# Joint query/key projection at 512 columns in the attention phase, with its weight-tile and scratch allocation

A Trainium2 kernel in Tile, reviewed for correctness before it was run.

## The reference

~~~python
import math
import jax, jax.numpy as jnp
from jax import lax
import numpy as np
D_MODEL = 1024
BATCH = 1
SEQ = 512
DEPTH = 1
ATTN_HEADS = 8
ATTN_HEAD_DIM = 64
ATTN_QK = ATTN_HEADS * 2 * ATTN_HEAD_DIM
ATTN_V = ATTN_HEADS * 2 * ATTN_HEAD_DIM
Q_BLOCK = 128
REL_BUCKETS = 32
REL_MAX_DIST = 128
SSM_EXPAND = 2
SSM_INNER = SSM_EXPAND * D_MODEL
SSM_HEAD_DIM = 64
SSM_HEADS = SSM_INNER // SSM_HEAD_DIM
SSM_GROUPS = 8
SSM_HEADS_PER_GROUP = SSM_HEADS // SSM_GROUPS
SSM_STATE = 128
SSM_CONV = 4
SSM_CHUNK = 128
SSM_CONV_DIM = SSM_INNER + 2 * SSM_GROUPS * SSM_STATE
FFN_DIM = ((8 * D_MODEL // 3 + 127) // 128) * 128
FFN_CONV = 3
N_BRANCHES = 2
IN_PROJ_SIZES = (ATTN_QK, ATTN_QK, ATTN_V, SSM_INNER, SSM_CONV_DIM, 2 * SSM_HEADS, N_BRANCHES * D_MODEL)
IN_PROJ_DIM = 2 * ATTN_QK + ATTN_V + SSM_INNER + SSM_CONV_DIM + 2 * SSM_HEADS + N_BRANCHES * D_MODEL
RMS_EPS = 1e-6
kernel_name = "hybrid_diffattn_bissd_convglu"
def rms_norm(x, w):
    xf = x.astype(jnp.float32)
    y = xf * lax.rsqrt(jnp.mean(xf * xf, axis=-1, keepdims=True) + RMS_EPS)
    return (y * w.astype(jnp.float32)).astype(x.dtype)
def split_columns(t, sizes):
    idx = np.cumsum(np.array(sizes[:-1])).tolist()
    return jnp.split(t, idx, axis=-1)
def dwconv_centred(u, w, b):
    width = w.shape[0]
    out = lax.conv_general_dilated(
        u, w[:, None, :].astype(u.dtype), window_strides=(1,),
        padding=[(width // 2, width - 1 - width // 2)],
        dimension_numbers=('NWC', 'WIO', 'NWC'), feature_group_count=u.shape[-1])
    return out + b.astype(u.dtype)
def t5_bucket(rel):
    half = REL_BUCKETS // 2
    max_exact = half // 2
    bucket = jnp.where(rel > 0, half, 0)
    n = jnp.abs(rel)
    nf = jnp.maximum(n, 1).astype(jnp.float32)
    large = max_exact + (jnp.log(nf / max_exact) / math.log(REL_MAX_DIST / max_exact)
                         * (half - max_exact)).astype(jnp.int32)
    large = jnp.minimum(large, half - 1)
    return bucket + jnp.where(n < max_exact, n, large)
def diff_attention(q, k, v, q_norm_w, k_norm_w, rel_bias, lam, lambda_init, subln_w):
    b, s, _ = q.shape
    q = rms_norm(q.reshape(b, s, ATTN_HEADS, 2, ATTN_HEAD_DIM), q_norm_w) * (ATTN_HEAD_DIM ** -0.5)
    k = rms_norm(k.reshape(b, s, ATTN_HEADS, 2, ATTN_HEAD_DIM), k_norm_w)
    v = v.reshape(b, s, ATTN_HEADS, 2 * ATTN_HEAD_DIM)
    nblk = s // Q_BLOCK
    q_blocks = jnp.moveaxis(q.reshape(b, nblk, Q_BLOCK, ATTN_HEADS, 2, ATTN_HEAD_DIM), 1, 0)
    kpos = jnp.arange(s, dtype=jnp.int32)
    table = rel_bias.astype(jnp.float32)
    def block(args):
        qb, start = args
        logits = jnp.einsum('bqhmd,bkhmd->bmhqk', qb, k, preferred_element_type=jnp.float32)
        qpos = start + jnp.arange(Q_BLOCK, dtype=jnp.int32)
        bias = table[t5_bucket(kpos[None, :] - qpos[:, None])]
        logits = logits + jnp.transpose(bias, (2, 0, 1))[None, None]
        p = jax.nn.softmax(logits, axis=-1)
        a = p[:, 0] - lam * p[:, 1]
        return jnp.einsum('bhqk,bkhe->bqhe', a.astype(v.dtype), v)
    starts = jnp.arange(nblk, dtype=jnp.int32) * Q_BLOCK
    o = lax.map(block, (q_blocks, starts))
    o = jnp.moveaxis(o, 0, 1).reshape(b, s, ATTN_HEADS, 2 * ATTN_HEAD_DIM)
    o = rms_norm(o, subln_w) * (1.0 - lambda_init)
    return o.reshape(b, s, ATTN_V)
def ssd_scan(xs, dt, a, bm, cm):
    b, s = xs.shape[:2]
    nc = s // SSM_CHUNK
    da = dt * a
    xdt = xs * dt[..., None]
    def to_chunks(t):
        return jnp.moveaxis(t.reshape(b, nc, SSM_CHUNK, *t.shape[2:]), 1, 0)
    mask = jnp.tril(jnp.ones((SSM_CHUNK, SSM_CHUNK), dtype=bool))[None, :, :, None, None]
    def step(state, inp):
        xc, dac, bc, cc = inp
        acs = jnp.cumsum(dac, axis=1)
        seg = acs[:, :, None] - acs[:, None, :]
        decay = jnp.exp(jnp.where(mask, seg, -jnp.inf))
        cb = jnp.einsum('blgn,bsgn->bgls', cc, bc)
        y = jnp.einsum('bgls,blsgr,bsgrp->blgrp', cb, decay, xc)
        y = y + jnp.einsum('blgn,bgrpn,blgr->blgrp', cc, state, jnp.exp(acs))
        to_end = jnp.exp(acs[:, -1:] - acs)
        state = state * jnp.exp(acs[:, -1])[..., None, None] + jnp.einsum('blgn,blgr,blgrp->bgrpn', bc, to_end, xc)
        return state, y
    init = jnp.zeros((b, SSM_GROUPS, SSM_HEADS_PER_GROUP, SSM_HEAD_DIM, SSM_STATE), jnp.float32)
    _, y = lax.scan(step, init, (to_chunks(xdt), to_chunks(da), to_chunks(bm), to_chunks(cm)))
    return jnp.moveaxis(y, 0, 1).reshape(xs.shape)
def bi_ssd(z, xbc, dt_raw, conv_w, conv_b, dt_bias_f, a_log_f, dt_bias_b, a_log_b, d_skip, norm_w):
    b, s, _ = z.shape
    gr = (SSM_GROUPS, SSM_HEADS_PER_GROUP)
    xbc = jax.nn.silu(dwconv_centred(xbc, conv_w, conv_b))
    xs, bm, cm = split_columns(xbc, (SSM_INNER, SSM_GROUPS * SSM_STATE, SSM_GROUPS * SSM_STATE))
    xs = xs.reshape(b, s, *gr, SSM_HEAD_DIM).astype(jnp.float32)
    bm = bm.reshape(b, s, SSM_GROUPS, SSM_STATE).astype(jnp.float32)
    cm = cm.reshape(b, s, SSM_GROUPS, SSM_STATE).astype(jnp.float32)
    dt_raw = dt_raw.astype(jnp.float32)
    dt_f = jax.nn.softplus(dt_raw[..., :SSM_HEADS] + dt_bias_f.astype(jnp.float32)).reshape(b, s, *gr)
    dt_b = jax.nn.softplus(dt_raw[..., SSM_HEADS:] + dt_bias_b.astype(jnp.float32)).reshape(b, s, *gr)
    a_f = -jnp.exp(a_log_f.astype(jnp.float32)).reshape(gr)
    a_b = -jnp.exp(a_log_b.astype(jnp.float32)).reshape(gr)
    y_f = ssd_scan(xs, dt_f, a_f, bm, cm)
    y_b = jnp.flip(ssd_scan(jnp.flip(xs, 1), jnp.flip(dt_b, 1), a_b, jnp.flip(bm, 1), jnp.flip(cm, 1)), 1)
    y = y_f + y_b + d_skip.astype(jnp.float32).reshape(gr)[..., None] * xs
    y = y.reshape(b, s, SSM_INNER) * jax.nn.silu(z.astype(jnp.float32))
    y = rms_norm(y.reshape(b, s, SSM_GROUPS, SSM_INNER // SSM_GROUPS), norm_w.reshape(SSM_GROUPS, -1))
    return y.reshape(b, s, SSM_INNER).astype(z.dtype)
def conv_glu(h, w_up, conv_w, conv_b, w_down):
    u = dwconv_centred(h @ w_up, conv_w, conv_b)
    gate, val = jnp.split(u, 2, axis=-1)
    return (jax.nn.silu(gate) * val) @ w_down
def setup_inputs(seed: int = 0) -> dict:
    key = jax.random.key(seed)
    ks = jax.random.split(key, 32)
    f32 = jnp.float32
    L = DEPTH
    def nrm(k, shape, scale):
        return jax.random.normal(k, shape, f32) * scale
    def gain(k, shape):
        return 1.0 + 0.02 * jax.random.normal(k, shape, f32)
    def dt_bias(k):
        u = jax.random.uniform(k, (L, SSM_HEADS), f32)
        dt = jnp.exp(u * (math.log(0.1) - math.log(0.001)) + math.log(0.001))
        return dt + jnp.log(-jnp.expm1(-dt))
    def a_log(k):
        return jnp.log(jax.random.uniform(k, (L, SSM_HEADS), f32, 1.0, 16.0))
    return {
        "x": jax.random.normal(ks[0], (BATCH, SEQ, D_MODEL), f32),
        "norm1_w": gain(ks[1], (L, D_MODEL)),
        "w_in": nrm(ks[2], (L, D_MODEL, IN_PROJ_DIM), D_MODEL ** -0.5),
        "q_norm_w": gain(ks[3], (L, ATTN_HEAD_DIM)),
        "k_norm_w": gain(ks[4], (L, ATTN_HEAD_DIM)),
        "rel_bias": nrm(ks[5], (REL_BUCKETS, ATTN_HEADS), 0.5),
        "lambda_q1": nrm(ks[6], (L, ATTN_HEAD_DIM), 0.1),
        "lambda_k1": nrm(ks[7], (L, ATTN_HEAD_DIM), 0.1),
        "lambda_q2": nrm(ks[8], (L, ATTN_HEAD_DIM), 0.1),
        "lambda_k2": nrm(ks[9], (L, ATTN_HEAD_DIM), 0.1),
        "subln_w": gain(ks[10], (L, 2 * ATTN_HEAD_DIM)),
        "w_attn_out": nrm(ks[11], (L, ATTN_V, D_MODEL), ATTN_V ** -0.5),
        "ssm_conv_w": nrm(ks[12], (L, SSM_CONV, SSM_CONV_DIM), SSM_CONV ** -0.5),
        "ssm_conv_b": nrm(ks[13], (L, SSM_CONV_DIM), 0.01),
        "dt_bias_f": dt_bias(ks[14]),
        "a_log_f": a_log(ks[15]),
        "dt_bias_b": dt_bias(ks[16]),
        "a_log_b": a_log(ks[17]),
        "d_skip": gain(ks[18], (L, SSM_HEADS)),
        "ssm_norm_w": gain(ks[19], (L, SSM_INNER)),
        "w_ssm_out": nrm(ks[20], (L, SSM_INNER, D_MODEL), SSM_INNER ** -0.5),
        "w_out": nrm(ks[21], (L, D_MODEL, D_MODEL), D_MODEL ** -0.5),
        "norm2_w": gain(ks[22], (L, D_MODEL)),
        "w_ffn_up": nrm(ks[23], (L, D_MODEL, 2 * FFN_DIM), D_MODEL ** -0.5),
        "ffn_conv_w": nrm(ks[24], (L, FFN_CONV, 2 * FFN_DIM), FFN_CONV ** -0.5),
        "ffn_conv_b": nrm(ks[25], (L, 2 * FFN_DIM), 0.01),
        "w_ffn_down": nrm(ks[26], (L, FFN_DIM, D_MODEL), FFN_DIM ** -0.5),
    }
def reference(x, norm1_w, w_in, q_norm_w, k_norm_w, rel_bias, lambda_q1, lambda_k1, lambda_q2, lambda_k2,
              subln_w, w_attn_out, ssm_conv_w, ssm_conv_b, dt_bias_f, a_log_f, dt_bias_b, a_log_b, d_skip,
              ssm_norm_w, w_ssm_out, w_out, norm2_w, w_ffn_up, ffn_conv_w, ffn_conv_b, w_ffn_down):
    for layer in range(DEPTH):
        lambda_init = 0.8 - 0.6 * math.exp(-0.3 * layer)
        h = rms_norm(x, norm1_w[layer])
        proj = h @ w_in[layer]
        q, k, v, z, xbc, dt_raw, gate_logits = split_columns(proj, IN_PROJ_SIZES)
        lam = (jnp.exp(jnp.sum(lambda_q1[layer].astype(jnp.float32) * lambda_k1[layer].astype(jnp.float32)))
               - jnp.exp(jnp.sum(lambda_q2[layer].astype(jnp.float32) * lambda_k2[layer].astype(jnp.float32)))
               + lambda_init)
        attn = diff_attention(q, k, v, q_norm_w[layer], k_norm_w[layer], rel_bias, lam, lambda_init,
                              subln_w[layer]) @ w_attn_out[layer]
        ssd = bi_ssd(z, xbc, dt_raw, ssm_conv_w[layer], ssm_conv_b[layer], dt_bias_f[layer], a_log_f[layer],
                     dt_bias_b[layer], a_log_b[layer], d_skip[layer], ssm_norm_w[layer]) @ w_ssm_out[layer]
        gate_attn, gate_ssd = jnp.split(gate_logits, N_BRANCHES, axis=-1)
        mixed = jax.nn.sigmoid(gate_attn) * attn + jax.nn.sigmoid(gate_ssd) * ssd
        x = x + mixed @ w_out[layer]
        x = x + conv_glu(rms_norm(x, norm2_w[layer]), w_ffn_up[layer], ffn_conv_w[layer], ffn_conv_b[layer],
                         w_ffn_down[layer])
    return x
_drawn_inputs = setup_inputs
def setup_inputs(seed=0):
    import zlib
    import numpy as np
    out = dict(_drawn_inputs(seed))
    spreads = {}
    factors = {'q_norm_w': 6.171,
     'k_norm_w': 7.848,
     'lambda_q1': 5.342,
     'lambda_k2': 8.0,
     'subln_w': 6.313,
     'ssm_conv_b': 7.442,
     'd_skip': 8.0,
     'ssm_norm_w': 5.791,
     'norm2_w': 4.326,
     'ffn_conv_b': 8.0}
    for name, (base, spread) in spreads.items():
        noise = np.random.default_rng([zlib.crc32(name.encode()), seed]).standard_normal(out[name].shape)
        drawn = base * np.exp(spread * noise) if base else spread * noise
        out[name] = __import__('jax').numpy.asarray(drawn.astype(out[name].dtype))
    for name, factor in factors.items():
        out[name] = (out[name] * factor).astype(out[name].dtype)
    return out
~~~

## The kernel before

This version passed the check below.

Parts that the change does not touch are left out, as marked.

~~~python
from contextlib import ExitStack
import concourse.bass as bass
import concourse.tile as tile
from concourse import mybir
from concourse.masks import make_identity
from concourse._compat import with_exitstack
F32 = mybir.dt.float32
F32R = mybir.dt.float32r
I32 = mybir.dt.int32
AF = mybir.ActivationFunctionType
ALU = mybir.AluOpType
AX = mybir.AxisListType
ADD, SUB, MUL, MAX, MIN = ALU.add, ALU.subtract, ALU.mult, ALU.max, ALU.min
P = 128
T = 512
D = 1024
NT = T // P
KD = D // P
HEADS = 8
GROUPS = 8
GH = 4
FFN = 2816
NF = FFN // P
EPS = 1e-6
LAMBDA_INIT = 0.2
CW = 256
HW = 512
C_Q, C_K, C_V, C_Z, C_X, C_B, C_C, C_DT, C_GA, C_GS = (
    0, 1024, 2048, 3072, 5120, 7168, 8192, 9216, 9280, 10304)
O_CW = 0
O_CB = O_CW + 4 * 32
O_SN = O_CB + 32
O_FW = O_SN + 16
O_FB = O_FW + 3 * 2 * NF
O_QN = O_FB + 2 * NF
O_KN = O_QN + 1
O_SUB = O_KN + 1
N_PP = O_SUB + 1
@with_exitstack
def hybrid_block_kernel(ctx: ExitStack, tc, x, w_in, w_attn, w_ssm, w_out, w_up, w_down,
                        pp_d, nw_d, rows_d, hd_d, relb_d, onehot_d, out, dbg=None):
    nc = tc.nc
    PS = bass.MemoryType.PSUM
    def pool(name, side="left", **kw):
        return tc.tile_pool(name=name, bufs=1, side=side, **kw)
    cpool = ctx.enter_context(pool("consts"))
    wpool = ctx.enter_context(pool("weights"))
    yopool = ctx.enter_context(pool("yo"))
    dram = ctx.enter_context(tc.tile_pool(name="dram", bufs=1, space=bass.MemoryType.DRAM))
    hstack = ExitStack()
    hpool = hstack.enter_context(pool("hbig"))
    V, A, G, PE, SY = nc.vector, nc.scalar, nc.gpsimd, nc.tensor, nc.sync
# ... lines 53 to 59 left out
    def open_banks(name, **banks):
        phase["stack"] = ExitStack()
        phase["pool"] = phase["stack"].enter_context(
            tc.tile_pool(name=name, bufs=1, space=PS, reuse_waits="tile"))
        phase["banks"] = banks
    def bank(tag):
        if tag not in phase["banks"]:
            tag = "t"
        return phase["pool"].tile([P, 512], F32, tag=tag, bufs=phase["banks"][tag], name=nm(tag))
    open_banks("psum1", mm=2, lg=4, t=2)
    ident = cpool.tile([P, P], F32, name="ident")
    make_identity(nc, ident)
    pp = cpool.tile([P, N_PP], F32, name="pp")
    small = cpool
    half_neg = cpool.tile([P, 16], F32, name="half_neg")
    G.memset(half_neg, -0.5)
    def rstd_of(ssq, k, n):
        v = small.tile([P, k], F32, tag=f"rsv{k}", bufs=2, name=nm("rsv"))
        y = small.tile([P, k], F32, tag=f"rsy{k}", bufs=3, name=nm("rsy"))
        G.tensor_scalar(v, ssq, 1.0 / n, EPS, MUL, ADD)
        G.tensor_tensor(y, v, half_neg[:, :k], ALU.pow)
        return y
    def rstd_newton(ssq, k, n):
        v = small.tile([P, k], F32, tag=f"rsv{k}", bufs=2, name=nm("rsv"))
        y = small.tile([P, k], F32, tag=f"rsy{k}", bufs=3, name=nm("rsy"))
        t = small.tile([P, k], F32, tag=f"rst{k}", bufs=2, name=nm("rst"))
        V.tensor_scalar(v, ssq, 1.0 / n, EPS, MUL, ADD)
        V.tensor_scalar(y.bitcast(I32), v.bitcast(I32), -0.5, float(0x5F3759DF), MUL, ADD)
        V.tensor_scalar(v, v, -0.5, None, MUL)
        for _ in range(3):
            V.tensor_tensor(t, y, y, MUL)
            V.tensor_tensor(t, t, v, MUL)
            V.scalar_tensor_tensor(y, t, 1.5, y, ADD, MUL)
        return y
    def wtile(tag, shape, dt, bufs):
        t = wpool.tile([P, 4 * CW], dt, tag=tag, bufs=bufs, name=nm(tag))
        n = shape[0] * shape[1]
        return t[:, :n].rearrange("p (k c) -> p k c", c=shape[1])
    def load_raw(srcs, k0, nk):
        raw = wtile("raw", (nk, sum(s.shape[-1] for s in srcs)), F32, 3)
        c0 = 0
        for s in srcs:
            n = s.shape[-1]
            SY.dma_start(raw[:, :, c0:c0 + n], s[:, k0:k0 + nk, :])
            c0 += n
        return raw
    class RowChunk:
        def __init__(self, srcs, nk=KD, cw=CW, share=(), between=None):
            hk = 4 * CW // cw
            self.hk, self.parts = hk, []
            for k0 in range(0, nk, hk):
                n = min(hk, nk - k0)
                raw = load_raw(srcs, k0, n)
                if between and not k0:
                    between()
                hi, lo = wtile("whi", (n, cw), F32R, 3), wtile("wlo", (n, cw), F32R, 3)
                A.copy(hi, raw)
                (G if k0 in share else V).tensor_tensor(lo, raw, f(hi), SUB)
                self.parts.append((hi, lo))
        def h(self, kt):
            return self.parts[kt // self.hk][0][:, kt % self.hk, :]
        def l(self, kt):
            return self.parts[kt // self.hk][1][:, kt % self.hk, :]
    class ColChunk:
        def __init__(self, srcs, nk=KD):
            raws = [(k0, min(4, nk - k0), load_raw(srcs, k0, min(4, nk - k0))) for k0 in range(0, nk, 4)]
            self.parts = []
            for j in range(2):
                hi, lo = wtile("whi", (nk, P), F32R, 3), wtile("wlo", (nk, P), F32R, 3)
                for k0, n, raw in raws:
                    src = raw[:, :, j * P:(j + 1) * P]
                    A.copy(hi[:, k0:k0 + n, :], src)
                    V.tensor_tensor(lo[:, k0:k0 + n, :], src, f(hi[:, k0:k0 + n, :]), SUB)
                self.parts.append((hi, lo))
        def h(self, j, kt):
            return self.parts[j][0][:, kt, :]
        def l(self, j, kt):
            return self.parts[j][1][:, kt, :]
    def wview(w):
        return w.rearrange("(kt p) c -> p kt c", p=P)
    w_in_v, w_attn_v, w_ssm_v, w_out_v, w_up_v, w_down_v = map(
        wview, (w_in, w_attn, w_ssm, w_out, w_up, w_down))
    def wcols(v, c0, n=CW):
        return v[:, :, c0:c0 + n]
    class Split:
        def __init__(self, his, los, per):
            self.per, self.hi, self.lo = per, his, los
        def h(self, kt, t0=0, n=T):
            return self.hi[kt // self.per][:, kt % self.per, t0:t0 + n]
        def l(self, kt, t0=0, n=T):
            return self.lo[kt // self.per][:, kt % self.per, t0:t0 + n]
    def mm3(ps, lhi, llo, rhi, rlo, first, last):
        PE.matmul(ps, lhsT=lhi, rhs=rhi, start=first, stop=False)
        PE.matmul(ps, lhsT=lhi, rhs=rlo, start=False, stop=False)
        PE.matmul(ps, lhsT=llo, rhs=rhi, start=False, stop=last)
    def feat(w, j, act, nk=KD, k0=0):
        return last_of(feat_steps(w, j, act, nk, k0))
    def feat_steps(w, j, act, nk=KD, k0=0):
        ps = bank("mm")
        for kt in range(nk):
            mm3(ps, w.h(j, kt), w.l(j, kt), act.h(k0 + kt), act.l(k0 + kt), kt == 0, kt == nk - 1)
            yield 0.64
        return ps
    def feat2(w, j, act, nk=KD):
        ps = bank("mm")
        for t0, n in ((0, T - P), (T - P, P)):
            for kt in range(nk):
                mm3(ps[:, t0:t0 + n], w.h(j, kt), w.l(j, kt), act.h(kt, t0, n), act.l(kt, t0, n),
                    kt == 0, kt == nk - 1)
        return ps
    def token(w, act, tb, nk=KD):
        return last_of(token_steps(w, act, tb, nk))
    def token_steps(w, act, tb, nk=KD):
        ps = bank("mm")[:, :CW]
        for kt in range(nk):
            mm3(ps, act.h(kt, tb * P, P), act.l(kt, tb * P, P), w.h(kt), w.l(kt), kt == 0, kt == nk - 1)
            yield 0.32
        return ps
    def mk_h():
        return hpool.tile([P, 4, T], F32R, tag="h", bufs=4, name=nm("h"))
    def mk_yo():
        return yopool.tile([P, 2, T], F32R, tag="yo", bufs=8, name=nm("yo"))
    def mk_yb(tag="yb"):
        return yopool.tile([P, 2, T], F32, tag=tag, bufs={"yb": 4, "yo": 8}[tag], name=nm("yb"))
    def norm_transpose(xw, xsrc, rstd, nrow, dst, tb):
        for q in range(2):
            c = slice(q * 512, (q + 1) * 512)
            V.scalar_tensor_tensor(xw[:, c], xsrc[:, c], rstd, nrow[q], MUL, MUL)
            ps = bank(("tq", "ta")[q])
            for i in range(4):
                PE.transpose(ps[:, i * P:(i + 1) * P], xw[:, (4 * q + i) * P:(4 * q + i + 1) * P], ident)
            per = dst.per
            for b in range(4 // per):
                kt = 4 * q + b * per
                src = ps[:, b * per * P:(b + 1) * per * P].rearrange("p (k t) -> p k t", t=P)
                hi = dst.hi[kt // per][:, kt % per:kt % per + per, tb * P:(tb + 1) * P]
                lo = dst.lo[kt // per][:, kt % per:kt % per + per, tb * P:(tb + 1) * P]
                A.copy(hi, src)
                V.tensor_tensor(lo, src, f(hi), SUB)
    HALVES = (slice(0, 512), slice(512, 1024))
    def run(gen):
        for _ in gen:
            pass
    def last_of(gen):
        while True:
            try:
                next(gen)
            except StopIteration as e:
                return e.value
    def weave(main, fill, ratio):
        owed = 0.0
        for _ in main:
            owed += ratio
            while owed >= 1.0:
                owed -= 1.0
                next(fill, None)
        run(fill)
    def chain(*gens):
        for g in gens:
            yield from g
    def wide(tag="yb"):
        return mk_yb(tag).rearrange("p a t -> p (a t)")
    warm = cpool.tile([P, 1], F32, name="warm")
    G.memset(warm, 0.0)
    A.activation(warm, warm, AF.Exp)
    hT = Split([mk_h(), mk_h()], [mk_h(), mk_h()], 4)
    xt = [wide() for _ in range(NT)]
    tabD = dram.tile([HEADS, 1024], F32, name="tabD")
# ... lines 228 to 230 left out
    for _ in range(2):
        ps = bank("mm")
        for i in range(4):
            PE.transpose(ps[:, i * P:(i + 1) * P], ident, ident)
    one1 = cpool.tile([1, P], F32, name="one1")
    G.memset(one1, 1.0)
    n1row = [bank("lg") for _ in range(2)]
    for q in range(2):
        PE.matmul(n1row[q], lhsT=one1, rhs=n1r[:, q * 512:(q + 1) * 512], start=True, stop=True)
    def norm1(tb):
        sq = wide("yo")
        ss = small.tile([P, 1], F32, tag="ss", bufs=2, name=nm("ss"))
        if tb == 0:
            s2 = small.tile([P, 2], F32, tag="ss2", bufs=2, name=nm("ss2"))
            A.activation(sq[:, HALVES[0]], xt[0][:, HALVES[0]], AF.Square, accum_out=s2[:, 0:1])
            V.tensor_tensor_reduce(sq[:, HALVES[1]], xt[0][:, HALVES[1]], xt[0][:, HALVES[1]], 1.0, 0.0,
                                   MUL, ADD, s2[:, 1:2])
            G.tensor_tensor(ss, s2[:, 0:1], s2[:, 1:2], ADD)
        else:
            A.activation(sq, xt[tb], AF.Square, accum_out=ss)
        norm_transpose(xt[tb], xt[tb], rstd_of(ss, 1, D), n1row, hT, tb)
    def col(i):
        return pp[:, i:i + 1]
    rows = cpool.tile([P, 4 * 64 + 32], F32, name="rows")
    nlam = cpool.tile([P, 1], F32, name="nlam")
    acsD = dram.tile([GROUPS, GH, 2, T], F32, name="acsD")
    eacsD = dram.tile([GROUPS, GH, 2, T], F32, name="eacsD")
    mixD = dram.tile([KD, P, T], F32, name="mixD")
    dtk = cpool.tile([P, NT, 64], F32, name="dtk")
    acs = cpool.tile([P, NT, 64], F32, name="acs")
    dskip = cpool.tile([P, 2 * GROUPS], F32, name="dskip")
    ones = cpool.tile([P, P], F32, name="ones")
    eps = cpool.tile([P, 1], F32, name="eps")
    elast = cpool.tile([P, NT, 64], F32, name="elast")
    wst = cpool.tile([P, NT, 64], F32, name="wst")
    hd = cpool.tile([64, 2], F32, name="hd")
    na = cpool.tile([64, 1], F32, name="na")
    def table(sp):
        def big():
            return sp.tile([P, NT, CW], F32, tag="v", bufs=2, name=nm("tab")).rearrange("p t c -> p (t c)")
        oh, tb_sb = big()[:32], big()[:HEADS]
        SY.dma_start(oh, onehot_d)
        rb = sp.tile([32, HEADS], F32, name="rb")
        SY.dma_start(rb, relb_d)
        for q in range(2):
            ps = bank("lg")
            PE.matmul(ps[:HEADS, :], lhsT=rb, rhs=oh[:, q * 512:(q + 1) * 512], start=True, stop=True)
            A.activation(tb_sb[:, q * 512:(q + 1) * 512], ps[:HEADS, :], AF.Copy, scale=-1.0)
        SY.dma_start(tabD, tb_sb)
    def parameters(sp):
# ... lines 281 to 287 left out
        pr = sp.tile([P, 2, 64], F32, name="pr")
        lv = rows[:, 0:256].rearrange("p (a b d) -> p a b d", a=2, b=2)
        G.tensor_tensor(pr, lv[:, :, 0, :], lv[:, :, 1, :], MUL)
        ls = sp.tile([P, 2], F32, name="ls")
        V.tensor_reduce(ls, pr, AX.X, ADD)
        A.activation(ls, ls, AF.Exp)
        V.tensor_tensor(nlam, ls[:, 1:2], ls[:, 0:1], SUB)
        V.tensor_scalar(nlam, nlam, -LAMBDA_INIT, None, ADD)
        G.tensor_scalar(pp[:, O_CW:O_SN], pp[:, O_CW:O_SN], 0.5, None, MUL)
        for w in range(3):
            c = O_FW + w * 2 * NF
            G.tensor_scalar(pp[:, c:c + NF], pp[:, c:c + NF], 0.5, None, MUL)
        G.tensor_scalar(pp[:, O_FB:O_FB + NF], pp[:, O_FB:O_FB + NF], 0.5, None, MUL)
        G.tensor_scalar(pp[:, O_QN:O_QN + 1], pp[:, O_QN:O_QN + 1], -0.125, None, MUL)
        G.tensor_scalar(pp[:, O_SUB:O_SUB + 1], pp[:, O_SUB:O_SUB + 1], 1.0 - LAMBDA_INIT, None, MUL)
    def gate_of(dst, ps):
        A.activation(dst, ps, AF.Tanh, scale=0.5)
    o_hi, o_lo = [], []
    gate_a = [None] * 4
    def dt_part(ap):
        wdt = ColChunk([wcols(w_in_v, C_DT, CW)])
        ps = yield from feat_steps(wdt, 0, hT)
        big = [wide("yo") for _ in range(3)]
        halves = [b[:, i:i + T] for b in big for i in (0, T)]
        xx, u, t, t2, p_ = (h[:64] for h in halves[:5])
        V.tensor_scalar(xx, ps[:64, :], hd[:, 0:1], None, ADD)
        A.activation(u, xx, AF.Abs)
        A.activation(u, u, AF.Exp, scale=-1.0)
        V.tensor_scalar(t, u, 2.0, None, ADD)
        for c in range(NT):
            V.reciprocal(t2[:, c * P:(c + 1) * P], t[:, c * P:(c + 1) * P])
# ... lines 319 to 323 left out
        V.scalar_tensor_tensor(p_, p_, 1.0, t, ADD, MUL)
        V.tensor_scalar(xx, xx, 0.0, None, MAX)
        V.scalar_tensor_tensor(p_, p_, 2.0, xx, MUL, ADD)
        A.activation(na, hd[:, 1:2], AF.Exp)
        V.tensor_scalar(na, na, -1.0, None, MUL)
        dtf, da, one, acf = p_, u, t, t2
        V.tensor_scalar(da, dtf, na, None, MUL)
        G.memset(one, 1.0)
        G.memset(one[:, 0:T:P], 0.0)
# ... lines 333 to 335 left out
        for src, dst in ((acf, acsD), (xx, eacsD)):
            for d in range(2):
                SY.dma_start(dst.rearrange("g h d l -> d (g h) l")[d], src[d * 32:(d + 1) * 32])
        yield None
        for src, dst in ((dtf, dtk), (acf, acs)):
            ps = bank("tq")
            for c in range(NT):
                PE.transpose(ps[:, c * 64:(c + 1) * 64], src[:, c * P:(c + 1) * P], ident[:64, :64])
            V.tensor_copy(dst.rearrange("p c h -> p (c h)"), ps[:, :256])
        sel = halves[5][:, :2 * P].rearrange("p (d l) -> p d l", d=2)
        G.memset(sel, 1.0)
        for d, row in ((0, P - 1), (1, 0)):
            G.affine_select(out=sel[:, d, :], in_=sel[:, d, :], pattern=[[0, P]], compare_op=ALU.is_equal,
                            fill=0.0, base=-row, channel_multiplier=1)
        yield None
        ps = bank("tq")
        psv = ps[:, :256].rearrange("p (c h) -> p c h", h=64)
        for d in range(2):
            for c in range(NT):
                PE.matmul(psv[:, c, d * 32:(d + 1) * 32], lhsT=sel[:, d, :], rhs=acs[:, c, d * 32:(d + 1) * 32],
                          start=True, stop=True)
        A.activation(elast, psv, AF.Exp)
        V.tensor_tensor(wst, psv, acs, SUB)
        A.activation(wst, wst, AF.Exp)
        V.tensor_tensor(wst, wst, dtk, MUL)
        V.tensor_scalar(dtk, dtk, 1.0e-37, None, MAX)
        A.activation(dtk, dtk, AF.Ln)
        V.tensor_tensor(acs, dtk, acs, SUB)
    with pool("attn", side="right", reuse_waits="tile") as ap:
        pairs, v_done = {}, set()
        def project(hp, w=None):
            ssq = ap.tile([P, 2, 16], F32, tag="ssq", bufs=2, name=nm("ssq"))
            qk = []
            for i, c0 in enumerate((C_Q, C_K)):
                if i or w is None:
                    w = RowChunk([wcols(w_in_v, c0 + hp * CW)])
                qt = ap.tile([P, NT, CW], F32, tag="qk", bufs=4, name=nm("qk"))
                qk.append(qt)
                for tb in range(NT):
                    ps = yield from token_steps(w, hT, tb)
                    A.copy(qt[:, tb, :], ps)
                    sq = ap.tile([P, CW], F32, tag="sq", bufs=2, name=nm("sq"))
                    A.activation(sq, ps, AF.Square)
                    V.tensor_reduce(ssq[:, i, tb * 4:(tb + 1) * 4],
                                    sq.rearrange("p (m d) -> p m d", d=64), AX.X, ADD)
                    yield 0.0
                r = rstd_of(ssq[:, i, :], 16, 64)
                v3 = qt.rearrange("p t (m d) -> p (t m) d", d=64)
                V.tensor_tensor(v3, v3, r.unsqueeze(2).broadcast_to([P, 16, 64]), MUL)
            w = RowChunk([wcols(w_in_v, C_V + hp * CW)])
            vt = ap.tile([P, NT, CW], F32, tag="v", bufs=2, name=nm("v"))
            pairs[hp] = (qk, vt)
            for tb in range(NT):
                ps = yield from token_steps(w, hT, tb)
                A.copy(vt[:, tb, :], ps)
                yield 0.0
            v_done.add(hp)
        def head_prep(h, i, parts):
            qk, _ = pairs[h // 2]
            ps = bank("tq")
            hh = h % 2
            for tb in range(NT):
                PE.transpose(ps[:, tb * P:(tb + 1) * P], qk[i][:, tb, hh * P:(hh + 1) * P], ident)
            hi = ap.tile([P, T], F32R, tag="qkh", bufs=4, name=nm("qkh"))
            lo = ap.tile([P, T], F32R, tag="qkl", bufs=4, name=nm("qkl"))
            hv_, lv_ = (hi[:, ::-1], lo[:, ::-1]) if i == 0 else (hi, lo)
            w = col((O_QN, O_KN)[i])
            A.activation(hv_, ps, AF.Copy, scale=w)
            V.scalar_tensor_tensor(lv_, ps, w, f(hv_), MUL, SUB)
            parts.append((hi, lo))
        def head_start(h):
            bias = ap.tile([P, 896], F32, tag="bias", bufs=2, name=nm("bias"))
            SY.dma_start(bias, bass.AP(tensor=tabD.tensor, offset=tabD.offset + h * 1024, ap=[[1, P], [1, 896]]))
            osb = ap.tile([P, NT, P], F32, tag="osb", bufs=2, name=nm("osb"))
            oss = ap.tile([P, NT], F32, tag="oss", bufs=2, name=nm("oss"))
            return bias, [], osb, oss
        probs, attT = {}, {}
        def logits(h, qb0, state):
            (qh, ql), (kh, kl) = state[1]
            lgs = [[bank("lg") for _ in range(2)] for _ in range(2)]
            for qb in (qb0, qb0 + 1):
                qs = slice(qb * P, (qb + 1) * P)
                for i, (a, b) in enumerate(((qh, kh), (qh, kl), (ql, kh))):
                    for m in range(2):
                        mp = slice(m * 64, m * 64 + 64)
                        PE.matmul(lgs[qb - qb0][m], lhsT=a[mp, qs], rhs=b[mp, :], start=(i == 0), stop=(i == 2))
            for qb in (qb0, qb0 + 1):
                softmaxes(h, qb, state, lgs[qb - qb0])
        def softmaxes(h, qb, state, lgs):
            bias = state[0]
            mn, sm, rs = (ap.tile([P, 2], F32, tag=t, bufs=6, name=nm(t)) for t in ("mn", "smx", "rs"))
            pe = []
            for m in range(2):
                ps = lgs[m]
                lg = ap.tile([P, T], F32, tag="lg", bufs=10, name=nm("lg"))
                V.tensor_tensor_reduce(lg, ps, bias[:, qb * P:qb * P + T], 1.0, 3.0e38, ADD, MIN, mn[:, m:m + 1])
                pe.append(lg)
            for m in range(2):
                A.activation(pe[m], pe[m], AF.Exp, scale=-1.0, bias=mn[:, m:m + 1], accum_out=sm[:, m:m + 1])
# ... lines 435 to 439 left out
        def prob_transpose(h, qb):
            ps = bank("ta")
            for kb in range(NT):
                PE.transpose(ps[:, kb * P:(kb + 1) * P], probs[h, qb][:, kb * P:(kb + 1) * P], ident)
            attT[h, qb] = at = ap.tile([P, T], F32, tag="at", bufs=2, name=nm("at"))
            A.copy(at, ps)
        def times_v(h, qb, state):
            _, _, osb, oss = state
            vt, hh, at = pairs[h // 2][1], h % 2, attT[h, qb]
            po = bank("av")[:, :P]
            for kb in range(NT):
                PE.matmul(po, lhsT=at[:, kb * P:(kb + 1) * P], rhs=vt[:, kb, hh * P:(hh + 1) * P],
                          start=(kb == 0), stop=(kb == NT - 1))
            V.tensor_copy(osb[:, qb, :], po)
            sq = ap.tile([P, P], F32, tag="osq", bufs=2, name=nm("osq"))
            A.activation(sq, po, AF.Square, accum_out=oss[:, qb:qb + 1])
        def head_end(h, state):
            _, _, osb, oss = state
            hh = h % 2
            if hh == 0:
                o_hi.append(mk_yo())
                o_lo.append(mk_yo())
            r = rstd_of(oss, NT, P)
            V.tensor_tensor(osb, osb, r.unsqueeze(2).broadcast_to([P, NT, P]), MUL)
            ps = bank("tq")
            for tb in range(NT):
                PE.transpose(ps[:, tb * P:(tb + 1) * P], osb[:, tb, :], ident)
            hi, lo = o_hi[-1][:, hh, ::-1], o_lo[-1][:, hh, ::-1]
            A.activation(hi, ps, AF.Copy, scale=col(O_SUB))
            V.scalar_tensor_tensor(lo, ps, col(O_SUB), f(hi), MUL, SUB)
        def attend(fill):
            STAGES = {"av": 0.86, "tr": 0.43, "qk": 1.95, "end": 0.43, "prep": 0.43}
            NEVER, SLOT, HOLD = 1.0e9, 1.5, 2.5
# ... lines 473 to 475 left out
            def after(stage, i, lag):
                return 0.0 if i < 0 else done[stage, i] + lag if (stage, i) in done else NEVER
            def when(stage):
                i = nxt[stage]
                if stage == "prep":
                    h = i // 2
                    if h == HEADS:
                        return NEVER
                    return max(normed.get(h // 2, NEVER), after("qk", 2 * h - 2, 0.0), after("end", h - 2, 0.0),
                               after("prep", i - 1, SLOT), after("end", nxt["end"] - 1, SLOT))
                if stage == "end":
                    if i == HEADS:
                        return NEVER
                    return max(after("av", NT * i + NT - 1, 7.5), after("prep", nxt["prep"] - 1, SLOT))
                if stage == "qk":
                    if i == HEADS * NT // 2:
                        return NEVER
                    return max(after("prep", i // 2 * 2 + 1, 2.2), after("qk", i - 1, 6.0),
                               after("tr", 2 * i - NT + 1, 0.0))
                if i == HEADS * NT:
                    return NEVER
                if stage == "tr":
                    return max(after("qk", i // 2, (11.0, 14.0)[i % 2]), after("tr", i - 1, 2.0))
                if i // (2 * NT) not in v_done:
                    return NEVER
                return max(after("tr", i, 4.2), after("av", i - 1, 1.2))
            def emit(stage):
                i = nxt[stage]
                h, qb = divmod(2 * i if stage == "qk" else i, NT)
                if stage == "prep":
                    if i % 2 == 0:
                        states[i // 2] = head_start(i // 2)
                    head_prep(i // 2, i % 2, states[i // 2][1])
                elif stage == "qk":
                    logits(h, qb, states[h])
                elif stage == "tr":
                    prob_transpose(h, qb)
                elif stage == "av":
                    times_v(h, qb, states[h])
                else:
                    head_end(i, states[i])
                nxt[stage] += 1
            while nxt["end"] < HEADS:
                for hp in pairs:
                    normed.setdefault(hp, clock + 7.0)
                ready = {stage: max(when(stage), 0.0 if stage == "qk" else used[-2] + HOLD) for stage in STAGES}
                stage = next((x for x in STAGES if ready[x] <= clock), None)
                if stage:
                    emit(stage)
                    clock += STAGES[stage]
                    done[stage, nxt[stage] - 1] = clock
                    if stage != "qk":
                        used.append(clock)
                    continue
                step = next(fill, None)
                clock = min(ready.values()) if step is None else clock + step
            run(fill)
        def dt_mixed(fill, dt, lag):
            owed = lag
            for step in fill:
                yield step
                owed += step
                if owed < lag:
                    continue
                owed = 0.0
                for step in dt:
                    if step is None:
                        break
                    yield step
            run(dt)
        def gate_attn():
            for cb in range(4):
                w = ColChunk([wcols(w_in_v, C_GA + cb * CW)])
                gate_a[cb] = mk_yb()
                for j in range(2):
                    ps = yield from feat_steps(w, j, hT)
                    gate_of(gate_a[cb][:, j, :], ps)
                    yield 0.0
        norm1(0)
        def load_x(tb):
            SY.dma_start(xt[tb], x[tb * P:(tb + 1) * P, :])
        first = project(0, RowChunk([wcols(w_in_v, C_Q)], share=(0,), between=lambda: load_x(1)))
        for tb in range(2, NT):
            load_x(tb)
# ... lines 560 to 564 left out
        parameters(ap)
        with tc.manual_schedule(engines={mybir.EngineType.PE}):
            attend(chain(first, dt_mixed(project(1), dt_part(ap), 15.0), project(2), project(3), gate_attn()))
    phase["stack"].close()
    open_banks("psum2", mm=3, lg=3, t=2)
    ctx.enter_context(phase["stack"])
    def attn_out():
        oT = Split(o_hi, o_lo, 2)
        for cb in range(4):
            w = ColChunk([wcols(w_attn_v, cb * CW)])
            for j in range(2):
                ps = feat(w, j, oT)
                g = gate_a[cb][:, j, :]
                V.scalar_tensor_tensor(g, g, 1.0, ps, ADD, MUL)
                SY.dma_start(mixD[2 * cb + j], g)
                yield
    y_hi, y_lo = [], []
    S_acc, gate_s = [None] * 4, [None] * 4
    with pool("ssd", side="right", reuse_waits="tile") as ap:
        ctxs = {}
        def conv_silu(ps, ct, tag, bufs):
            a = ap.tile([P, T], F32, tag=tag, bufs=bufs, name=nm(tag))
# ... lines 587 to 590 left out
            th = ap.tile([P, T], F32, tag="th", bufs=2, name=nm("th"))
# ... lines 592 to 594 left out
        def ssd_prep(g):
            w = ColChunk([wcols(w_in_v, C_B + g * P, P), wcols(w_in_v, C_C + g * P, P)])
            BT = conv_silu(feat(w, 0, hT), 16 + g, "bc", 4)
            yield
            CT = conv_silu(feat(w, 1, hT), 24 + g, "bc", 4)
            yield
            btok = ap.tile([P, NT, P], F32, tag="btok", bufs=2, name=nm("btok"))
            ps = bank("t")
            for c in range(NT):
                PE.transpose(ps[:, c * P:(c + 1) * P], BT[:, c * P:(c + 1) * P], ident)
            A.copy(btok.rearrange("p c n -> p (c n)"), ps)
            cb = ap.tile([P, NT, P], F32, tag="cb", bufs=2, name=nm("cb"))
            ps = bank("t")
            for c in range(NT):
                PE.matmul(ps[:, c * P:(c + 1) * P], lhsT=BT[:, c * P:(c + 1) * P], rhs=CT[:, c * P:(c + 1) * P],
                          start=True, stop=True)
            A.copy(cb.rearrange("p c l -> p (c l)"), ps)
            w = ColChunk([wcols(w_in_v, C_X + g * CW)])
            xf = []
            for j in range(2):
                xf.append(conv_silu(feat(w, j, hT), 2 * g + j, "xf", 4))
                yield
            xtok = ap.tile([P, NT, CW], F32, tag="xtok", bufs=2, name=nm("xtok"))
            for c2 in range(2):
                ps = bank("t")
                for ci in range(2):
                    for j in range(2):
                        c = 2 * c2 + ci
                        PE.transpose(ps[:, (2 * ci + j) * P:(2 * ci + j + 1) * P], xf[j][:, c * P:(c + 1) * P], ident)
                A.copy(xtok[:, 2 * c2:2 * c2 + 2, :].rearrange("p c n -> p (c n)"), ps)
            w = ColChunk([wcols(w_in_v, C_Z + g * CW)])
            sz = []
            for j in range(2):
                ps = feat(w, j, hT)
                sz.append(ap.tile([P, T], F32, tag="sz", bufs=4, name=nm("sz")))
                A.activation(sz[j], ps, AF.Tanh, scale=0.5)
                V.scalar_tensor_tensor(sz[j], sz[j], 1.0, ps, ADD, MUL)
                yield
            ctxs[g] = (CT, btok, cb, xtok, xf, sz)
        decays, grown = {}, {}
        def decay(p):
# ... lines 636 to 638 left out
            X = grown[p] = ap.tile([P, 2, T], F32, tag="X", bufs=2, name=nm("X"))
            for i in range(2):
                h = 2 * j + i
                E = decays[p, i] = ap.tile([P, 2, T], F32, tag="E", bufs=4, name=nm("E"))
# ... lines 643 to 654 left out
        def ssd_group(g):
            CT, btok, cb, xtok, xf, sz = ctxs[g]
            h0 = g * GH
            S = ap.tile([P, 6, CW], F32, tag="S", bufs=1, name=nm("S"))
# ... lines 659 to 662 left out
            def contribution(c, dirs):
                xw = ap.tile([P, 2, CW], F32, tag="xw", bufs=2, name=nm("xw"))
                for i, d in enumerate(dirs):
                    G.tensor_tensor(heads(xw[:, i, :]), heads(xtok[:, c, :]),
                                    hv(wst, c, d).unsqueeze(2).broadcast_to([P, GH, 64]), MUL)
                ps = bank("t")
                n = len(dirs) * CW
                PE.matmul(ps[:, :n], lhsT=btok[:, c, :], rhs=xw.rearrange("p d q -> p (d q)")[:, :n],
                          start=True, stop=True)
                return ps
# ... lines 673 to 677 left out
            ps = contribution(0, (0,))
            A.copy(S[:, 1, :], ps[:, :CW])
            ps = contribution(3, (1,))
            A.copy(S[:, 4, :], ps[:, :CW])
            ps = contribution(1, (0, 1))
            carry(S[:, 3, :], S[:, 1, :], 1, 0, ps[:, :CW])
            A.copy(S[:, 0, :], ps[:, CW:])
            ps = contribution(2, (0, 1))
            carry(S[:, 5, :], S[:, 3, :], 2, 0, ps[:, :CW])
            carry(S[:, 2, :], S[:, 4, :], 2, 1, ps[:, CW:])
            e = hv(elast, 1, 1)
            for h in range(GH):
                s = slice(h * 64, (h + 1) * 64)
                V.scalar_tensor_tensor(S[:, 0, s], S[:, 2, s], e[:, h:h + 1], S[:, 0, s], MUL, ADD)
            yield
            sqs = []
            for j in range(2):
                p = 2 * g + j
                Ws = [decays.pop((p, i))[:, 0, :] for i in range(2)]
                X = grown.pop(p)
# ... lines 698 to 717 left out
                sq = ap.tile([P, T], F32, tag="ysq", bufs=2, name=nm("ysq"))
# ... lines 719 to 736 left out
            yield
        def ssm_out(q, finish=None):
            act = Split(y_hi[2 * q:2 * q + 2], y_lo[2 * q:2 * q + 2], 2)
            for cb in range(4):
# ... lines 741 to 773 left out
        def base(kt):
            m = ap.tile([P, T], F32, tag="th", bufs=2, name=nm("mixa"))
# ... lines 776 to 790 left out
    with pool("norm2", side="right", reuse_waits="tile") as sp:
        wo = []
        for hf in range(2):
            for k0 in range(0, KD, 2):
                raw = load_raw([wcols(w_out_v, hf * HW, HW)], k0, 2)
                hi = sp.tile([P, 2, HW], F32R, name=nm("woh"))
                lo = sp.tile([P, 2, HW], F32R, name=nm("wol"))
# ... lines 798 to 800 left out
        n2row = sp.tile([P, D], F32, name="n2row")
# ... lines 802 to 805 left out
        for tb in range(NT):
            ss2 = small.tile([P, 2], F32, tag="ss2", bufs=2, name=nm("ss2"))
            sq = sp.tile([P, D], F32, tag="sq", bufs=2, name=nm("sq"))
# ... lines 809 to 817 left out
            ss = small.tile([P, 1], F32, tag="ss", bufs=2, name=nm("ss"))
            V.tensor_tensor(ss, ss2[:, 0:1], ss2[:, 1:2], ADD)
            norm_transpose(sq, x2[tb], rstd_of(ss, 1, D), [n2row[:, c] for c in HALVES], h2, tb)
    hstack.close()
    apool = ctx.enter_context(pool("act", reuse_waits="tile"))
    fpool = ctx.enter_context(pool("ffn", side="right", reuse_waits="tile"))
    def mk_act():
        return apool.tile([P, 2, T], F32R, tag="act", bufs=NF, name=nm("act"))
    act = Split([mk_act() for _ in range(NF // 2)], [mk_act() for _ in range(NF // 2)], 2)
    def conv3(ps, ct, tag):
        a = fpool.tile([P, T], F32, tag=tag, bufs=2, name=nm(tag))
# ... lines 829 to 832 left out
    for cb in range(NF // 2):
        wg = ColChunk([wcols(w_up_v, cb * CW)])
        gates = []
        for j in range(2):
            a = conv3((feat2 if cb == j == 0 else feat)(wg, j, h2), 2 * cb + j, "ga")
            th = fpool.tile([P, T], F32, tag="th", bufs=2, name=nm("th"))
# ... lines 839 to 894 left out
def _build(arrays):
    import concourse.bacc as _bacc
    nc = _bacc.Bacc("TRN2", target_bir_lowering=False, num_devices=1)
    args = [nc.dram_tensor(n, a.shape, mybir.dt.from_np(a.dtype), kind="ExternalInput").ap()
            for n, a in arrays.items()]
    o = nc.dram_tensor("out_dram", (T, D), F32, kind="ExternalOutput").ap()
# ... lines 901 to 911 left out
~~~

## The change

For head pairs 1 to 3 the query and key projections are fused into one pass. Each activation block is the stationary operand of one pass that streams 512 weight columns into a full PSUM bank, in place of two passes of 256 columns. The weights then come in four K slices of two: three use the existing weight buffers, and the fourth borrows two "yb" slots that are free until the attention gates are made. Squares, their reductions and the PSUM copies are widened to match, and the key normalisation moves to the vector-engine Newton routine so that the two rsqrt chains do not queue on one engine.

~~~diff
--- before.py
+++ after.py
@@ -103,17 +103,20 @@
             SY.dma_start(raw[:, :, c0:c0 + n], s[:, k0:k0 + nk, :])
             c0 += n
         return raw
     class RowChunk:
-        def __init__(self, srcs, nk=KD, cw=CW, share=(), between=None):
+        def __init__(self, srcs, nk=KD, cw=CW, share=(), between=None, spare=None):
             hk = 4 * CW // cw
             self.hk, self.parts = hk, []
             for k0 in range(0, nk, hk):
                 n = min(hk, nk - k0)
                 raw = load_raw(srcs, k0, n)
                 if between and not k0:
                     between()
-                hi, lo = wtile("whi", (n, cw), F32R, 3), wtile("wlo", (n, cw), F32R, 3)
+                if spare and k0 + hk >= nk:
+                    hi, lo = spare((n, cw)), spare((n, cw))
+                else:
+                    hi, lo = wtile("whi", (n, cw), F32R, 3), wtile("wlo", (n, cw), F32R, 3)
                 A.copy(hi, raw)
                 (G if k0 in share else V).tensor_tensor(lo, raw, f(hi), SUB)
                 self.parts.append((hi, lo))
         def h(self, kt):
@@ -168,18 +171,21 @@
                     kt == 0, kt == nk - 1)
         return ps
     def token(w, act, tb, nk=KD):
         return last_of(token_steps(w, act, tb, nk))
-    def token_steps(w, act, tb, nk=KD):
-        ps = bank("mm")[:, :CW]
+    def token_steps(w, act, tb, nk=KD, cw=CW):
+        ps = bank("mm")[:, :cw]
         for kt in range(nk):
             mm3(ps, act.h(kt, tb * P, P), act.l(kt, tb * P, P), w.h(kt), w.l(kt), kt == 0, kt == nk - 1)
-            yield 0.32
+            yield 0.32 * cw / CW
         return ps
     def mk_h():
         return hpool.tile([P, 4, T], F32R, tag="h", bufs=4, name=nm("h"))
     def mk_yo():
         return yopool.tile([P, 2, T], F32R, tag="yo", bufs=8, name=nm("yo"))
+    def spare_tile(shape):
+        t = yopool.tile([P, 2, T], F32R, tag="yb", bufs=4, name=nm("yw"))
+        return t.rearrange("p a t -> p (a t)").rearrange("p (k c) -> p k c", c=shape[1])
     def mk_yb(tag="yb"):
         return yopool.tile([P, 2, T], F32, tag=tag, bufs={"yb": 4, "yo": 8}[tag], name=nm("yb"))
     def norm_transpose(xw, xsrc, rstd, nrow, dst, tb):
         for q in range(2):
@@ -364,25 +370,28 @@
     with pool("attn", side="right", reuse_waits="tile") as ap:
         pairs, v_done = {}, set()
         def project(hp, w=None):
             ssq = ap.tile([P, 2, 16], F32, tag="ssq", bufs=2, name=nm("ssq"))
-            qk = []
-            for i, c0 in enumerate((C_Q, C_K)):
-                if i or w is None:
-                    w = RowChunk([wcols(w_in_v, c0 + hp * CW)])
-                qt = ap.tile([P, NT, CW], F32, tag="qk", bufs=4, name=nm("qk"))
-                qk.append(qt)
+            qk = ap.tile([P, 2, NT, CW], F32, tag="qk", bufs=2, name=nm("qk"))
+            cols_ = [wcols(w_in_v, c0 + hp * CW) for c0 in (C_Q, C_K)]
+            for parts in ((0,), (1,)) if hp == 0 else ((0, 1),):
+                i0, n = parts[0], len(parts)
+                if parts == (0, 1):
+                    w = RowChunk(cols_, cw=2 * CW, spare=spare_tile)
+                elif i0:
+                    w = RowChunk(cols_[1:])
                 for tb in range(NT):
-                    ps = yield from token_steps(w, hT, tb)
-                    A.copy(qt[:, tb, :], ps)
-                    sq = ap.tile([P, CW], F32, tag="sq", bufs=2, name=nm("sq"))
+                    ps = yield from token_steps(w, hT, tb, cw=n * CW)
+                    A.copy(qk[:, i0:i0 + n, tb, :], ps.rearrange("p (i c) -> p i c", i=n))
+                    sq = ap.tile([P, 2 * CW], F32, tag="sq", bufs=2, name=nm("sq"))[:, :n * CW]
                     A.activation(sq, ps, AF.Square)
-                    V.tensor_reduce(ssq[:, i, tb * 4:(tb + 1) * 4],
-                                    sq.rearrange("p (m d) -> p m d", d=64), AX.X, ADD)
+                    V.tensor_reduce(ssq[:, i0:i0 + n, tb * 4:(tb + 1) * 4],
+                                    sq.rearrange("p (i m d) -> p i m d", i=n, d=64), AX.X, ADD)
                     yield 0.0
-                r = rstd_of(ssq[:, i, :], 16, 64)
-                v3 = qt.rearrange("p t (m d) -> p (t m) d", d=64)
-                V.tensor_tensor(v3, v3, r.unsqueeze(2).broadcast_to([P, 16, 64]), MUL)
+                for i in parts:
+                    r = (rstd_of if i == i0 else rstd_newton)(ssq[:, i, :], 16, 64)
+                    v3 = qk[:, i].rearrange("p t (m d) -> p (t m) d", d=64)
+                    V.tensor_tensor(v3, v3, r.unsqueeze(2).broadcast_to([P, 16, 64]), MUL)
             w = RowChunk([wcols(w_in_v, C_V + hp * CW)])
             vt = ap.tile([P, NT, CW], F32, tag="v", bufs=2, name=nm("v"))
             pairs[hp] = (qk, vt)
             for tb in range(NT):
@@ -394,9 +403,9 @@
             qk, _ = pairs[h // 2]
             ps = bank("tq")
             hh = h % 2
             for tb in range(NT):
-                PE.transpose(ps[:, tb * P:(tb + 1) * P], qk[i][:, tb, hh * P:(hh + 1) * P], ident)
+                PE.transpose(ps[:, tb * P:(tb + 1) * P], qk[:, i, tb, hh * P:(hh + 1) * P], ident)
             hi = ap.tile([P, T], F32R, tag="qkh", bufs=4, name=nm("qkh"))
             lo = ap.tile([P, T], F32R, tag="qkl", bufs=4, name=nm("qkl"))
             hv_, lv_ = (hi[:, ::-1], lo[:, ::-1]) if i == 0 else (hi, lo)
             w = col((O_QN, O_KN)[i])
~~~

## The check

The check is the build for the chip, then a run in the instruction-level simulator with its race detector on. The run must end, and the outputs must be finite and agree with the reference within bounds. The ways it can end:

A. it passes
B. a data race: two accesses to the same memory (SBUF, PSUM or DRAM) that nothing orders, a PSUM bank conflict among them
C. a semaphore race: a wait that different increments can meet, or an increment or clear that is not ordered with a wait and can change what the wait sees
D. deadlock or hang: instructions wait on each other for ever, whether the build finds the cycle, the simulator stops, or the run times out
E. NaN or inf turns up in an output or on the way
F. wrong values: finite, but they differ from the reference by more than the check allows
G. a read of memory that was never written or still holds another tile's data, or an access out of bounds
H. the build refuses the kernel: no space, an operand or instruction that the hardware rules do not allow, or a check of the builder such as low-precision accumulation
I. the chip stops the program with an error

## The review, before the run

**Weight slots `whi`/`wlo`, three buffers each. This is the riskiest place.**
- With `cw=2 * CW`, `hk = 4 * CW // cw` is 2. The loop over `k0` therefore runs for 0, 2, 4 and 6.
- `if spare and k0 + hk >= nk` holds only at `k0 = 6`. Slices 0, 2 and 4 take three `whi` and three `wlo` tiles, which is every slot of both tags.
- In the old code a Q chunk had `hk = 4` and two slices, so one slot of each tag stayed free.

**Who else asks for these slots while the chunk is live.**
- The fill is `dt_mixed(project(1), dt_part(ap), 15.0)`, which starts with `owed = lag`.
- The first step of `project(1)` comes after its chunk is created and after the three matmuls of `tb=0, kt=0`. At that point `owed` is 15.64, so `dt` starts at once.
- `dt_part` opens with `wdt = ColChunk(...)`, whose part 0 needs one `whi` and one `wlo`. It then emits all eight K steps of `feat_steps(wdt, 0, hT)`. `dt_mixed` returns to `project(1)` only at the first `yield None`.

**PE order.** This all runs under `tc.manual_schedule(engines={mybir.EngineType.PE})`, so PE keeps the written order: QK `tb=0, kt=0`, then the dt matmuls, then the rest of QK.
- The first dt matmul needs `wdt` part 0 to be written.
- That write needs a `whi` slot, so one of the three QK slices must be released.
- Each QK slice is read again for `tb` 1 to 3, and those matmuls sit behind the dt matmul on PE.
- This is a closed cycle. No reordering on ACT, DVE or the DMA queue breaks it.

**Why the old version passed.** Q slice 0, Q slice 1 and dt part 0 made exactly three. Dt part 1 waited for a slot too, but part 0's slot comes free after the dt matmuls, which come before the rest of Q on PE. The new demand is four against three, and the spare tiles cover only the fourth QK slice.

**`yb` slots: safe.** `xt` uses all four and is read by `norm1` and `norm_transpose` before the pair-1 chunk. Pairs 1, 2 and 3 take two each, and pair 3 reuses slots whose readers come earlier in PE order. `gate_a` takes four after that. The F32R and F32 tiles have the same 4 KiB size.

**Pairs 2 and 3: safe alone.** The V chunk before them and the V chunk after them wait only on matmuls that are earlier on PE.

**PSUM: safe.** `bank("mm")[:, :cw]` is 512 fp32 columns, exactly the one-bank limit that the Trainium skill's PSUM page gives. The open QK accumulation and the dt accumulation use the two separate `mm` banks.

**Shapes: safe.**
- `qk[:, i0:i0 + n, tb, :]` is `[P, n, 256]` and matches the rearranged `ps`.
- The reduction takes `[P, n, 4, 64]` to `[P, n, 4]`.
- `qk[:, i]` merges `(t m)` with a uniform stride of 64.
- `head_prep` uses the new index order.
- For pair 0, `w` is replaced by `RowChunk(cols_[1:])` on the second trip.

**Buffer reuse: safe.** `qk` has two buffers of 8 KiB in place of four of 4 KiB. It still holds two pairs.

**Numerics: safe.** `rstd_newton` does three Newton steps on mean square plus EPS. The per-column accumulation order is unchanged.

**SBUF space: tight.** `sq` grows by 2 KiB in total. Weights, `yo` and `hbig` hold 116 KiB. The attention pool holds about 81 KiB and the visible constants about 9 KiB. That is near 206 KiB against the roughly 208 KiB that the Trainium skill's SBUF page calls usable. Hidden lines could tip it.

The place that deserves the least trust is the three-slot weight pool where `dt_part` is woven into `project(1)`.

Chances: A 5%, B 1%, C 1%, D 84%, E 0.5%, F 1.5%, G 1%, H 5.5%, I 0.5%.

Forecast: D

## The result

The version deadlocked.

~~~text
DeadlockException: Deadlock detected!
Tile bias_248_1321 (needed by I-1322, InstDMACopy from kernel.py::417) is waiting for a slot of tag 'bias' of pool 'attn' (bufs=2); all of that tag's slots are held by bias_111_709, bias_87_607.
Tile whi_134_761 (needed by I-763, InstTensorCopy from kernel.py::134) is waiting for a slot of tag 'whi' of pool 'weights' (bufs=3); all of that tag's slots are held by whi_120_728, whi_123_735, whi_126_742.
Tile raw_237_1239 (needed by I-1240, InstDMACopy from kernel.py::103) is waiting for a slot of tag 'raw' of pool 'weights' (bufs=3); all of that tag's slots are held by raw_132_757, raw_133_759, raw_234_1233.
If the tiles on a line above must be live at the same time, raise bufs= for their tag or give some of them another tag.
  line 917, in kernel: nc = _build(arrays)
  line 910, in _build: with tile.TileContext(nc, schedule_with_timeline_sim=True) as tc:
~~~

## The repair

A later version passed the same check. Against the failing version:

~~~diff
--- before.py
+++ after.py
@@ -533,20 +533,25 @@
                     emit(stage)
                     clock += STAGES[stage]
                     done[stage, nxt[stage] - 1] = clock
                     if stage != "qk":
                         used.append(clock)
                     continue
                 step = next(fill, None)
                 clock = min(ready.values()) if step is None else clock + step
             run(fill)
+        def stage(dt):
+            for step in dt:
+                if step is None:
+                    break
+                yield step
         def dt_mixed(fill, dt, lag):
-            owed = lag
+            owed = 0.0
             for step in fill:
                 yield step
                 owed += step
                 if owed < lag:
                     continue
                 owed = 0.0
                 for step in dt:
                     if step is None:
                         break
@@ -566,20 +571,21 @@
         first = project(0, RowChunk([wcols(w_in_v, C_Q)], share=(0,), between=lambda: load_x(1)))
         for tb in range(2, NT):
             load_x(tb)
         for tb in range(1, NT):
             norm1(tb)
         table(ap)
         while not pairs:
             next(first)
         parameters(ap)
+        dt = dt_part(ap)
         with tc.manual_schedule(engines={mybir.EngineType.PE}):
-            attend(chain(first, dt_mixed(project(1), dt_part(ap), 15.0), project(2), project(3), gate_attn()))
+            attend(chain(first, stage(dt), dt_mixed(project(1), dt, 15.0), project(2), project(3), gate_attn()))
     phase["stack"].close()
     open_banks("psum2", mm=3, lg=3, t=2)
     ctx.enter_context(phase["stack"])
     def attn_out():
         oT = Split(o_hi, o_lo, 2)
         for cb in range(4):
             w = ColChunk([wcols(w_attn_v, cb * CW)])
             for j in range(2):
                 ps = feat(w, j, oT)
~~~

## Which parts matter

Each of these was run through the same check:

- only the part of the repair at lines 542 to 543 (from `def dt_mixed(fill, dt, lag):`) of the failing version: deadlocked ("DeadlockException: Deadlock detected! / Tile whi_179_970 (needed by I-972, InstTensorCopy from kernel.py::134) is waiting for a slot of tag 'whi' of pool 'weights' (bufs=3); all of that tag's slots are held by whi_120_728, whi_123_735, whi_126_742. / Tile raw_235_1224 (needed by I-1225, InstDMACopy from kernel.py::103) is waiting for a slot of tag 'raw' of pool 'weights' (bufs=3); all of that tag's slots are held by raw_177_966, raw_178_968, raw_232_1218.")

## Why

The fault is the combination of three pieces of code:
- the joint chunk `w = RowChunk(cols_, cw=2 * CW, spare=spare_tile)`
- the weaving in `dt_mixed`, which starts `dt_part` while that chunk still has reads to come (here after one K step, by `owed = lag`)
- the fixed PE order from `with tc.manual_schedule(engines={mybir.EngineType.PE})`

**Slots.** With `cw=2 * CW`, `hk` is 2, so the chunk has four K slices. `if spare and k0 + hk >= nk` holds only at `k0 = 6`. Slices 0, 2 and 4 take all three `whi` and all three `wlo` slots. In the version that passed, a Q chunk had two slices and left one slot of each tag free.

**Order in the code.** `project(1)` writes its chunk and emits the three matmuls of `tb = 0`, `kt = 0`. `owed` is then 15.0 + 0.64, so `dt_part` starts. It makes `wdt = ColChunk(...)` and emits eight K steps before `project(1)` goes on.

The first of those matmuls reads part 0 of `wdt`, which needs a `whi` slot. Each held slice is read again for `tb` 1 to 3, and those matmuls come later on PE. The holders are earlier in the code than the waiter, but their last readers are later. PE waits for the slot, and the slot waits for PE.

**The message fits.** A RowChunk slice names raw, whi and wlo in turn, hence whi 120, 123 and 126. The spare slice takes 128 to 130 and the `mm` bank 131. ColChunk's two raws are 132 and 133, and its first hi tile is 134. Line 134 is ColChunk's `A.copy`.

**The other two lines of the message read as consequences.** raw_132 and raw_133 feed the blocked copies, so they stay held. raw_234 takes the third raw slot, and its own copy comes later in the `whi` order, so raw_237 waits. The two `bias` holders need work that is still to come. Which softmax each awaits is not counted here.

**What removes it.** The repair builds `dt = dt_part(ap)` once and places `stage(dt)` in the chain between `first` and `dt_mixed(project(1), dt, 15.0)`. The dt weights are then written and used up before the joint chunk exists. By the printed lines, no `whi` or `wlo` wait in this phase then points to work that is later on PE. This cures the cycle: `bufs` is unchanged and no check is switched off.

**What does not.** Changing `owed = lag` to `owed = 0.0` alone still deadlocked, with the same three holders. The joint pass is 4 × 8 × 0.64 = 20.48. The delay of 15 is reached at step 24 (15.36), the last K step of `tb = 2`. All three slices are still needed for `tb = 3`, so the dt chunk (whi_179) meets the same full tag.

**Not settled.** `stage(dt)` with `owed = lag` kept was not run. As printed, the later stages of `dt_part` make no weight tiles, so the `whi` cycle should be gone without `owed = 0.0`. Whether that version passes is unknown. Other cures, such as a fourth `whi`/`wlo` buffer or spare tiles for the dt chunk, were not run either.

## On a chip

The build stops, so no program reaches a chip. The cycle is real and not a quirk of the checker: by the code, PE in this order needs data that can only be loaded into a slot which later PE work still reads. The Trainium skill's page on debugging hangs lists an unsatisfiable set of waits as a cause of a kernel-level hang; no chip run is shown.

## The review in hindsight

The review was right in both letter and mechanism. What decided it was the count "The new demand is four against three, and the spare tiles cover only the fourth QK slice", taken together with the PE order. From `owed = lag` it worked out that dt starts after one K step, and it named the slices whose later reads close the cycle. The tile numbers in the message follow that order exactly.

The check on why the earlier version passed was worth making. It showed that dt part 1 waits without harm, because part 0's slot comes free after the dt matmuls, while part 0 fits beside the two Q slices.

The review left SBUF space open at about 206 KiB. The repair leaves those tile sizes unchanged and its version passed, so the space was enough.

## What to carry to other kernels

When a chunk grows to take every slot of a tag, list every other generator that asks for that tag while the chunk is live. Place each request in the order of any engine whose order is fixed. Where work on that engine needs the waiting tile, check that the last reader of a held slot comes earlier on that engine than that work.

Delaying an interleaved piece by a time budget helps only if the budget outlasts a holder's last read. Here 15 against 20.48 still deadlocked, and the repair, which finishes the part of the piece that reads weight tiles before the chunk is made, passed.
